# A change to a kernel

A Trainium2 kernel in raw Bass. Each change is traced through the code before it is run; then its result is given, and at the end why.

## The inputs

From the reference program:

~~~python
D_MODEL = 1024
BATCH = 1
SEQ = 256
DEPTH = 2
CTX_LEN = 256
GRID_W = 64
HEAD_DIM = 64
N_Q_HEADS = 8
N_KV_HEADS = 2
GQA_GROUP = N_Q_HEADS // N_KV_HEADS
Q_WIDTH = N_Q_HEADS * HEAD_DIM
KV_WIDTH = N_KV_HEADS * HEAD_DIM
CONV_WIDTH = D_MODEL - Q_WIDTH
CONV_KERNEL = 31
IN_COLS = Q_WIDTH + 2 * KV_WIDTH + 2 * CONV_WIDTH
Q_BLOCK = 128
ROPE_THETA = 10000.0
ATTN_SCALE = HEAD_DIM ** -0.5
PEER_HEADS = 8
PEER_KEYS = 128
PEER_N = PEER_KEYS * PEER_KEYS
PEER_QDIM = 128
PEER_HALF = PEER_QDIM // 2
PEER_TOPK = 16
PEER_CHUNK = 128
EPS = 1e-6
DEPTH_2 = 1
D_MIX = D_MODEL
D_ATTN = D_MIX // 2
N_Q_HEADS_2 = D_ATTN // HEAD_DIM
Q_PER_KV = N_Q_HEADS_2 // N_KV_HEADS
WINDOW = 128
BLOCK = WINDOW
D_SSM = D_MIX - D_ATTN
SSM_GROUP = 16
N_SSM_GROUPS = D_SSM // SSM_GROUP
STATE = 64
D_KV = N_KV_HEADS * HEAD_DIM
D_IN = D_ATTN + 2 * D_KV + D_SSM
D_FF = ((8 * D_MODEL // 3 + 127) // 128) * 128
N_MOD = 9
_drawn_inputs = setup_inputs
def setup_inputs(seed=0):
    out = dict(first_inputs(seed))
    for name, value in second_inputs(seed + 1).items():
        if name != "x":
            out[name + "_2"] = value
    return out
def setup_inputs(seed=0):
    import zlib
    import numpy as np
    out = dict(_drawn_inputs(seed))
    spreads = {}
    factors = {'q_gain': 8.0,
     'k_gain': 8.0,
     'conv_b': 3.409,
     'ln_g': 4.512,
     'ln_b': 4.835,
     'beta_attn': 4.75,
     'beta_conv': 4.914,
     'final_g': 2.85,
     'g_pre_ff1_2': 5.216,
     'g_post_ff1_2': 7.48,
     'g_pre_mix_2': 3.383,
     'g_post_mix_2': 12.21,
     'attn_sinks_2': 16.012,
     'ssm_a_re_2': 64.0,
     'ssm_a_im_2': 36.12,
     'ssm_log_step_2': 44.72,
     'ssm_b_re_2': 51.664,
     'ssm_b_im_2': 58.36,
     'ssm_c_re_2': 57.12,
     'ssm_c_im_2': 53.408,
     'ssm_b_glu_2': 39.808,
     'g_attn_out_2': 23.726,
     'g_ssm_out_2': 26.055,
     'g_pre_ff2_2': 5.677,
     'g_post_ff2_2': 26.998}
    for name, (base, spread) in spreads.items():
        noise = np.random.default_rng([zlib.crc32(name.encode()), seed]).standard_normal(out[name].shape)
        drawn = base * np.exp(spread * noise) if base else spread * noise
        out[name] = __import__('jax').numpy.asarray(drawn.astype(out[name].dtype))
    for name, factor in factors.items():
        out[name] = (out[name] * factor).astype(out[name].dtype)
    return out
~~~

## The kernel

This version passes the check below. Parts that the changes do not touch are left out, as marked.

~~~python
from contextlib import ExitStack
import numpy as np
import concourse.bass as bass
from concourse import mybir
F32 = mybir.dt.float32
F32R = mybir.dt.float32r
U32 = mybir.dt.uint32
ALU = mybir.AluOpType
ACT = mybir.ActivationFunctionType
AX = mybir.AxisListType
RING = 4
SLOT = 2048
AREA = 16300
EPS = 1e-6
FILL_A = (3, 3)
FILL_B = (5, 6)
FILL_C = (5, 6)
FILL_W = (2, 3)
TWO_PI = 6.283185307179586
VEC = {}
def _layout():
    n = 0
    for l in range(2):
        for name, w in (("b_mod", 48), ("q_gain", 1), ("k_gain", 1), ("conv_w", 124), ("conv_b", 4),
                        ("ln_g", 4), ("ln_b", 4), ("beta_attn", 4), ("beta_conv", 4)):
            VEC[f"{name}{l}"] = (n, w)
            n += w
    for name, w in (("c", 8), ("c_ctx", 8), ("c2", 8), ("final_g", 8), ("b_ada", 72), ("pre1", 8), ("post1", 8),
                    ("prem", 8), ("postm", 8), ("pre2", 8), ("post2", 8), ("ssm_d", 4), ("b_glu", 4), ("g_attn", 4),
                    ("g_ssm", 4), ("a_re", 16), ("a_im", 16), ("log_step", 16), ("sinks", 8)):
        VEC[name] = (n, w)
        n += w
    VEC["n"] = n
_layout()
CON = {}
def _con_layout():
    n = 0
    for name, w in (("ones", 128), ("blk", 128), ("ident", 128), ("rot", 128), ("cos", 256), ("sin", 256),
                    ("iota", 128), ("eps", 2), ("sel", 2)):
        CON[name] = (n, w)
        n += w
    CON["n"] = n
_con_layout()
class Program:
    def __init__(self, nc, ctx):
        self.nc, self.ctx = nc, ctx
        self.queue = {e: [] for e in ("pe", "act", "dve", "pool", "sp")}
        self.count = {e: 0 for e in self.queue}
        self.sem = {e: ctx.enter_context(nc.semaphore(f"done_{e}")) for e in self.queue}
        self.seen = {e: {} for e in self.queue}
        self.held = {}
    def new_sem(self, name):
        self.sem[name] = self.ctx.enter_context(self.nc.semaphore(name))
        self.count[name] = 0
        return name
    def wait(self, e, waits):
        todo = [waits]
        while todo:
            w = todo.pop()
            if w is None:
# ... lines 61 to 64 left out
            s, v = w
            if self.seen[e].get(s, 0) < v:
                self.seen[e][s] = v
                self.queue[e].append((s, v))
    def put(self, e, make, *waits):
        self.wait(e, list(waits) + [self.held.pop(e, None)])
        self.count[e] += 1
        self.queue[e].append((make, e, 1))
        return (e, self.count[e])
    def dma(self, e, sem, out, in_, *waits):
        self.wait(e, list(waits) + [self.held.pop(e, None)])
        self.count[sem] += 16
        self.queue[e].append((lambda eng: eng.dma_start(out, in_), sem, 16))
        return (sem, self.count[sem])
    def last(self, e):
        return (e, self.count[e])
    def phase(self, engines=("pe", "act", "dve")):
        now = [self.last(e) for e in engines]
        for e in list(engines) + ["pool"]:
            self.held[e] = [self.held.get(e), now]
    def emit(self, e, eng):
        for item in self.queue[e]:
            if len(item) == 2:
                eng.wait_ge(self.sem[item[0]], item[1])
            else:
                make, s, by = item
                make(eng).then_inc(self.sem[s], by)
def build(nc, A, out):
    with ExitStack() as ctx:
        _build(nc, ctx, A, out)
def _build(nc, ctx, A, out):
    pr = Program(nc, ctx)
    def sb(name, n):
        return ctx.enter_context(nc.sbuf_tensor(name, [128, n], F32))
    XT = sb("xT", 4096).rearrange("p (k t) -> p k t", k=8)
    fr = ctx.enter_context(nc.sbuf_tensor("fr", [128, 16384], F32R))
    HRs = [fr[:, 0:8192].rearrange("p (s k t) -> p s k t", s=2, k=8)]
    SR = [fr[:, 8192 + 2048 * i:8192 + 2048 * i + 2048].rearrange("p (s n) -> p s n", s=2) for i in range(2)]
    AG = [fr[:, 12288 + 2048 * i:12288 + 2048 * i + 2048].rearrange("p (s a t) -> p s a t", s=2, a=2) for i in range(2)]
    ACC = sb("acc", 4096).rearrange("p (k t) -> p k t", k=8)
# ... lines 105 to 109 left out
    ringt = sb("ring", RING * SLOT)
    area = sb("area", AREA)
    PS = [ctx.enter_context(nc.psum_tensor(f"ps{i}", [128, 512], F32)) for i in range(8)]
    scratch = nc.dram_tensor("w_scratch", (16, 128, 32, 128), F32, kind="Internal").ap()
    gscratch = nc.dram_tensor("g_scratch", (128, 128, 512), F32, kind="Internal").ap()
    def C(name):
        o, w = CON[name]
        return con[:, o:o + w]
    def V(name, j=None, w=1):
        o, n = VEC[name]
        return vec[:, o:o + n] if j is None else vec[:, o + j:o + j + w]
    MOD = [mods[:, 96 * l:96 * l + 96].rearrange("p (m s) -> p m s", s=2) for l in range(2)]
    ADA = mods[:, 192:264]
    bank_free = [None] * 8
    bank_next = [0]
    kept = set()
    def bank():
        while bank_next[0] % 8 in kept:
            bank_next[0] += 1
        b = bank_next[0] % 8
        bank_next[0] += 1
        return b
    pieces = []
    class Piece:
        def __init__(self, src, n):
            self.n = len(pieces)
            self.src, self.size = src, n
            self.release = None
            self.slot = self.n % RING
            self.ap = ringt[:, self.slot * SLOT:self.slot * SLOT + n]
            self.here = (slot_sem[self.slot], 16 * (self.n // RING + 1))
            pieces.append(self)
    slot_sem = [pr.new_sem(f"slot{i}") for i in range(RING)]
    def weight(w, c0, cols):
        k = w.shape[0] // 128
        src = w.rearrange("(k p) m -> p k m", p=128)[:, :, c0:c0 + cols]
        p = Piece(src, k * cols)
        p.w = p.ap.rearrange("p (k m) -> p k m", k=k)
        return p
    def mm(b, parts, *waits, first=True):
        def make(eng):
            for o, pairs in parts:
                for n, (lhs, rhs) in enumerate(pairs):
                    ins = eng.matmul(o, lhs, rhs, start=(n == 0), stop=(n == len(pairs) - 1))
            return ins
        return pr.put("pe", make, bank_free[b] if first else None, *waits)
    def tp(b, parts, *waits):
        def make(eng):
            for o, i in parts:
                ins = eng.transpose(o, i, C("ident"))
            return ins
        return pr.put("pe", make, bank_free[b], *waits)
    def act(o, i, f, *waits, **kw):
        return pr.put("act", lambda e: e.activation(o, i, f, **kw), *waits)
    def tt(o, a, b, op, *waits, e="dve"):
        return pr.put(e, lambda g: g.tensor_tensor(o, a, b, op), *waits)
    def ts(o, a, s1, s2, op0, op1, *waits, e="dve"):
        if op1 is None:
            return pr.put(e, lambda g: g.tensor_scalar(o, a, s1, None, op0), *waits)
        return pr.put(e, lambda g: g.tensor_scalar(o, a, s1, s2, op0, op1), *waits)
    def stt(o, a, s, b, op0, op1, *waits):
        return pr.put("dve", lambda g: g.scalar_tensor_tensor(out=o, in0=a, scalar=s, in1=b, op0=op0, op1=op1), *waits)
    def cp(o, i, *waits, e="dve"):
        if e == "act":
            return pr.put(e, lambda g: g.copy(o, i), *waits)
        return pr.put(e, lambda g: g.tensor_copy(o, i), *waits)
    M, AD, SU = ALU.mult, ALU.add, ALU.subtract
    def two_parts(hi, lo, x, *waits):
        t = cp(hi, x, *waits, e="act")
        return tt(lo, x, hi.bitcast(F32), SU, t, *waits)
    slot_free = [None] * 4
    slot_next = [0]
    def take_slot():
        i = slot_next[0] % len(SR)
        slot_next[0] += 1
        return i
    def split(x, shape, *waits):
        i = take_slot()
        t = two_parts(SR[i][:, 0, :], SR[i][:, 1, :], x, slot_free[i], *waits)
        v = [SR[i][:, s, :].rearrange("p (k m) -> p k m", k=shape) for s in range(2)]
        return i, v, t
    def three(lhs, rhs, terms):
        return [(lhs(a, k), rhs(b, k)) for k in terms for a, b in ((0, 0), (0, 1), (1, 0))]
    def project_all(w, order, T, t_in, take, lo=0, K=8):
        todo = []
        for c0 in order:
            cols = min(256, w.shape[1] - c0)
            todo.append((c0, cols))
        made = []
        def ahead():
            if todo:
                c0, cols = todo.pop(0)
                p = weight(w, c0, cols)
                for i in range(cols // 128):
                    made.append((c0 // 128 + i, p, i))
        pending = None
        while True:
            if not made:
                ahead()
            nxt = None
            if made:
                m, p, i = made.pop(0)
                x = p.w[:, :, 128 * i:128 * i + 128]
                sl = take_slot()
                hi = SR[sl][:, 0, :].rearrange("p (k m) -> p k m", k=8)
                lw = SR[sl][:, 1, :].rearrange("p (k m) -> p k m", k=8)
                t = two_parts(hi, lw, x, slot_free[sl], p.here)
                p.release = [t, pr.last("act")]
                nxt = (m, sl, (hi, lw), t)
            if pending is not None:
                m, sl, v, t = pending
                b = bank()
                t = mm(b, [(PS[b][:, 0:T - lo], three(lambda a, k: v[a][:, k, :], lambda c, k: HRs[0][:, c, k, lo:T],
                                                      range(8)))], t_in, t)
                slot_free[sl] = t
                take(m, b, t)
            if nxt is None:
                break
            pending = nxt
    class Lay:
        def __init__(self, base=0):
            self.at = base
        def take(self, n):
            v = area[:, self.at:self.at + n]
            self.at += n
            assert self.at <= AREA, self.at
            return v
# ... lines 237 to 239 left out
    t_x = pr.dma("act", s_x, XT, A["xT"].rearrange("(k p) t -> p k t", p=128))
    SC = scs[:, 0:256].rearrange("p (k s) -> p k s", s=32)
# ... lines 242 to 247 left out
    row_next = [0]
    def mod_vectors(w, c0, n, rhs, bias, dst, width, got):
        for j in range(n // 2):
            p = weight(w, 128 * c0 + 256 * j, 256)
            b = bank()
            def rows(eng, p=p, b=b):
                for i in range(2):
                    for q in range(4):
                        k = 2 * q + i
                        ins = eng.matmul(PS[b][32 * q:32 * q + 32, 0:256], rhs(k), p.w[:, k, :], start=(i == 0),
                                         stop=(i == 1))
                return ins
# ... lines 260 to 278 left out
        yield
    def mod_layer(l, c0, n, got):
        return mod_vectors(A["w_mod"][l], c0, n, lambda k: SC[:, k, :],
                           V(f"b_mod{l}", c0, n).unsqueeze(2).to_broadcast([128, n, 2]), MOD[l][:, c0:c0 + n, :], 2, got)
    def ada_layer(got):
        return mod_vectors(A["w_ada"], 0, 72, lambda k: SC2[:, k, :], V("b_ada"), ADA, 1, got)
    later = []
    def some(n):
        while n > 0 and later:
            if next(later[0], "end") == "end":
                later.pop(0)
                continue
            n -= 1
    def inverse_root(src, chunks, T, sq, rstd, n, eps_col, *waits, lhs="ones"):
        ts_sq = []
        for k in range(chunks):
            ts_sq.append(act(sq(k), src(k), ACT.Square, *waits))
        b = bank()
        t = mm(b, [(PS[b][:, 0:T], [(C(lhs), sq(k)) for k in range(chunks)])], ts_sq[-1], t_con)
        t = act(rstd, PS[b][:, 0:T], ACT.Sqrt, t, pr.last("dve"), scale=1.0 / n, bias=C("eps")[:, eps_col:eps_col + 1])
        bank_free[b] = t
        return pr.put("dve", lambda g: g.reciprocal(rstd, rstd), t)
    def add1(v):
        return ts(v, v, 1.0, None, AD, None, pr.last("dve"))
    def modulated(streams, T, mult_of, add_of, rstd, *waits, gain=None):
        t = inverse_root(lambda k: XT[:, k, 0:T], 8, T, lambda k: ACC[:, k, 0:T], rstd[:, 0:T], 1024, 0,
                         t_x, pr.last("dve"), pr.last("pe"))
# ... lines 306 to 314 left out
        for k in range(8):
            for s, (a, z) in streams:
                done[k] = ts(ACC[:, k, a:z], ACC[:, k, a:z], mult_of(k, s), add_of(k, s), M, AD, done[k], *waits)
        for k in range(8):
            t2 = two_parts(HRs[0][:, 0, k, 0:T], HRs[0][:, 1, k, 0:T], ACC[:, k, 0:T], done[k])
        return t2
    BOTH = [(0, (0, 256)), (1, (256, 512))]
    def attend(q, kT, vtok, dest, lay, tiles, q0, sinks, bias, t_in, side=lambda: None):
        W_ = 128 * max(len(k) for k in tiles)
# ... lines 324 to 332 left out
        def scores(n):
# ... lines 334 to 336 left out
            N = 128 * len(keys)
# ... lines 338 to 341 left out
            S = PS[b][:, 0:N]
            P = P3[n % 3][:, 0:N]
# ... lines 344 to 359 left out
        def turn(n):
# ... lines 361 to 363 left out
            PT = PT2[kv]
# ... lines 365 to 376 left out
        def values(i, kv):
            base = 64 * kv
            PT = PT2[kv]
# ... lines 380 to 398 left out
        LAG = 2
        for n in range(len(todo) + LAG + 1):
            if n < len(todo):
                scores(n)
            side()
            if 0 <= n - LAG < len(todo):
                turn(n - LAG)
            m = n - LAG - 1
            if m >= 0 and todo[m][2] == nq - 1:
                t = values(todo[m][0], todo[m][1])
        return t
    def merged(parts_of, T, beta, sq, rstd, t_ins):
        for half in range(2):
            t = inverse_root(lambda k: parts_of(half, k), 4, T, lambda k: sq[:, 4 * half + k, 0:T],
                             rstd[:, 0:T], 512, 0, t_ins[half], pr.last("pe"))
            ds = []
            for k in range(4):
                o = parts_of(half, k)
                ds.append(stt(o, o, beta(half, k), rstd[:, 0:T], M, M, t))
            for k in range(4):
                t = two_parts(HRs[0][:, 0, 4 * half + k, 0:T], HRs[0][:, 1, 4 * half + k, 0:T], parts_of(half, k), ds[k])
        return t
    def mixer(l):
        last = l == 1
        T = 512
        Tq = 256 if last else 512
        streams_q = BOTH[:1] if last else BOTH
        lay = Lay()
        q = lay.take(2048).rearrange("p (k t) -> p k t", k=4)
        kk = lay.take(512)
        vT = lay.take(512)
        vtok = lay.take(512).rearrange("p (c d) -> p c d", c=4)
        gp = lay.take(4 * 2 * 286).rearrange("p (c s t) -> p c s t", c=4, s=2)
        y = lay.take(2048).rearrange("p (k t) -> p k t", k=4)
        OT = lay.take(2048).rearrange("p (k t) -> p k t", k=4)
        rstd = lay.take(512)
        tmps = [lay.take(512) for _ in range(4)]
        t = modulated(BOTH, 512, lambda k, s: MOD[l][:, 8 + k, s:s + 1], lambda k, s: MOD[l][:, k, s:s + 1], rstd,
                      mod1[l])
        t_h = [t]
        W = A["w_in"][l]
        t_ms = pr.put("pool", lambda g: g.memset(gp, 0.0))
        got = {}
        def take_qk(m, b, t):
            o = q[:, m, 0:Tq] if m < 4 else kk[:, :] if m == 4 else vT[:, :]
            t = cp(o, PS[b][:, 0:Tq if m < 4 else 512], t, e="act")
            bank_free[b] = t
            got[m] = t
        project_all(W, [0, 256], Tq, t_h, take_qk)
        project_all(W, [512], 512, t_h, take_qk)
        t_q, t_v = got[3], got[5]
        b = bank()
        t = tp(b, [(PS[b][:, 128 * c:128 * c + 128], vT[:, 128 * c:128 * c + 128]) for c in range(4)], t_v)
        t_vt = cp(vtok, PS[b][:, :].rearrange("p (c d) -> p c d", c=4), t, e="act")
        bank_free[b] = t_vt
        sgs = {}
        def take_u(m, b, t):
            if m >= 10:
                sg = tmps[m % 2][:, 0:Tq]
                t = act(sg, PS[b][:, 0:Tq], ACT.Sigmoid, t, sgs.get(("free", m % 2)))
                sgs[m - 10] = (sg, t)
                bank_free[b] = t
            else:
                i = m - 6
                sg, t1 = sgs[i]
                for s, (a, z) in streams_q:
                    got["g"] = tt(gp[:, i, s, 15:271], PS[b][:, a:z], sg[:, a:z], M, t, t1, t_ms)
                sgs[("free", m % 2)] = got["g"]
                bank_free[b] = got["g"]
        project_all(W, [1280, 768, 1536, 1024], Tq, t_h, take_u)
        t_g = got["g"]
        for i in range(5):
            X = q[:, i, 0:Tq] if i < 4 else kk[:, :]
            TT = Tq if i < 4 else 512
            gain = V(f"q_gain{l}" if i < 4 else f"k_gain{l}")
            t1 = act(tmps[2][:, 0:TT], X, ACT.Square, pr.last("pe"))
            b = bank()
            t1 = mm(b, [(PS[b][:, 0:TT], [(C("blk"), tmps[2][:, 0:TT])])], t1)
            t1 = act(tmps[3][:, 0:TT], PS[b][:, 0:TT], ACT.Sqrt, t1, pr.last("dve"), scale=1.0 / 64, bias=C("eps")[:, 0:1])
            bank_free[b] = t1
            t1 = pr.put("dve", lambda g, TT=TT: g.reciprocal(tmps[3][:, 0:TT], tmps[3][:, 0:TT]), t1)
            t1 = stt(X, X, gain, tmps[3][:, 0:TT], M, M, t1)
            b = bank()
            t2 = mm(b, [(PS[b][:, 0:256], [(C("rot"), X[:, 0:256])])], t1)
            t3 = tt(tmps[0][:, 0:256], PS[b][:, 0:256], C("sin"), M, t2)
            bank_free[b] = t3
            t3 = tt(X[:, 0:256], X[:, 0:256], C("cos"), M, t2)
            t_qk = tt(X[:, 0:256], X[:, 0:256], tmps[0][:, 0:256], AD, t3)
        t_conv = {}
        def taps():
            for j in range(31):
                for i in range(4):
                    w = V(f"conv_w{l}", 31 * i + j)
                    for_s = gp[:, i, 0:len(streams_q), j:j + 256]
                    o = y[:, i, 0:Tq].rearrange("p (s t) -> p s t", t=256)
                    if j == 0:
                        t_conv[i] = ts(o, for_s, w, V(f"conv_b{l}", i), M, AD, t_g)
                    else:
                        t_conv[i] = stt(o, for_s, w, o, M, AD, t_conv[i])
                    yield
        tap = taps()
        def side(n=4 if not last else 8):
            for _ in range(n):
                next(tap, None)
            some(2)
        lay_a = Lay(lay.at)
        t_in = [t_qk, t_vt]
        t_o = attend(q, kk, vtok, lambda i: OT[:, i, 0:256], lay_a, [[0, 1, 2, 3]] * 2, 0, None, None, t_in, side)
        if not last:
            lay_a = Lay(lay.at)
            pr.phase(("pe", "act", "dve"))
            t_o = attend(q, kk, vtok, lambda i: OT[:, i, 256:512], lay_a, [[2, 3]] * 2, 256, None, None, t_in, side)
        for _ in tap:
            pass
        t_y = list(t_conv.values())
        b = bank()
        t = mm(b, [(PS[b][:, 0:Tq], [(C("ones"), y[:, k, 0:Tq]) for k in range(4)])], t_y)
        mu = tmps[0][:, 0:Tq]
        t = ts(mu, PS[b][:, 0:Tq], 1.0 / 512, None, M, None, t)
        bank_free[b] = t
        for k in range(4):
            t1 = tt(y[:, k, 0:Tq], y[:, k, 0:Tq], mu, SU, t)
        t = inverse_root(lambda k: y[:, k, 0:Tq], 4, Tq, lambda k: ACC[:, k, 0:Tq], rstd[:, 0:Tq], 512, 1, t1)
        for k in range(4):
            t1 = stt(y[:, k, 0:Tq], y[:, k, 0:Tq], V(f"ln_g{l}", k), rstd[:, 0:Tq], M, M, t)
            t_c = act(y[:, k, 0:Tq], y[:, k, 0:Tq], ACT.Silu, t1, bias=V(f"ln_b{l}", k))
        t = merged(lambda h, k: (OT if h == 0 else y)[:, k, 0:Tq], Tq,
                   lambda h, k: V(f"beta_attn{l}" if h == 0 else f"beta_conv{l}", k), ACC, rstd, [t_o, t_c])
        def take_o(m, b, t):
            for s, (a, z) in streams_q:
                t2 = stt(XT[:, m, a:z], PS[b][:, a:z], MOD[l][:, 16 + m, s:s + 1], XT[:, m, a:z], M, AD, t, mod2[l])
            bank_free[b] = t2
        project_all(A["w_o"][l], [0, 256, 512, 768], Tq, t, take_o)
        pr.phase()
    s_wst = [pr.new_sem(f"s_wst{i}") for i in range(2)]
# ... lines 534 to 537 left out
    def peer(l):
        T = 256 if l == 1 else 512
        if l == 1:
            HRs[0] = fr[:, 0:4096].rearrange("p (s k t) -> p s k t", s=2, k=8)
            for i in range(2):
                SR.append(fr[:, 4096 + 2048 * i:4096 + 2048 * i + 2048].rearrange("p (s n) -> p s n", s=2))
                slot_free[2 + i] = pr.last("pe")
        nt = T // 128
        streams = BOTH[:1] if l == 1 else BOTH
        lay = Lay()
        GS = [lay.take(512) for _ in range(2)]
# ... lines 549 to 552 left out
        SW = [lay.take(256) for _ in range(4)]
        TS_ = lay.take(256).rearrange("p (h r) -> p h r", r=16)
        TI = lay.take(256).bitcast(U32).rearrange("p (h r) -> p h r", r=16)
# ... lines 556 to 561 left out
        OH = lay.take(8 * 256).rearrange("p (h c q j) -> p h c q j", h=2, c=2, q=4)
        stage = [ACC[:, 4 * i:4 * i + 4, :].rearrange("p k t -> p (k t)") for i in range(2)]
        keys = lay.take(1024).rearrange("p (h k) -> p h k", h=8)
        t_h = modulated(streams, T, lambda k, s: MOD[l][:, 32 + k, s:s + 1], lambda k, s: MOD[l][:, 24 + k, s:s + 1],
                        rstd, mod2[l])
        got = {}
        def take_q(m, b, t):
            t = cp(qT[:, m, 0:T], PS[b][:, 0:T], t, e="act")
            bank_free[b] = t
            got["q"] = t
        some(100)
        project_all(A["peer_wq"][l], [0, 256, 512, 768], T, t_h, take_q)
        t_q = got["q"]
        pk = Piece(A["keysT"][l], 1024)
        t_keys = cp(keys, pk.ap.rearrange("p (h k) -> p h k", h=8), pk.here, e="act")
        pk.release = t_keys
        u_piece = {}
        u_made = {}
        def u_split(a):
            if a % 2 == 0:
                u_piece[a // 2] = Piece(A["peer_uT"][l, a // 2], 2048)
            p = u_piece[a // 2]
            u_made[a] = split(p.ap[:, 1024 * (a % 2):1024 * (a % 2) + 1024], 8, p.here)
            p.release = [u_made[a][2], pr.last("act")]
        def u_high(a):
            if a % 2 == 0:
                u_piece[a // 2] = Piece(A["peer_uT"][l, a // 2], 2048)
            p = u_piece[a // 2]
            i = take_slot()
            x = p.ap[:, 1024 * (a % 2):1024 * (a % 2) + 1024]
            u_made[a] = (i, x, cp(SR[i][:, 0, :], x, slot_free[i], p.here, e="act"))
        def u_low(a):
            i, x, t = u_made[a]
            p = u_piece[a // 2]
            t = tt(SR[i][:, 1, :], x, SR[i][:, 0, :].bitcast(F32), SU, t, p.here)
            p.release = [t, pr.last("act")]
            u_made[a] = (i, [SR[i][:, s, :].rearrange("p (k m) -> p k m", k=8) for s in range(2)], t)
        def u_product(a, steps):
            i, v, t = u_made.pop(a)
            b = bank()
            kept.add(b)
            pairs = three(lambda s, k: v[s][:, k, :], lambda s, k: HRs[0][:, s, k, 0:T], range(8))
            per = -(-len(pairs) // steps)
            for n in range(0, len(pairs), per):
                def make(eng, n=n):
                    for m in range(n, min(n + per, len(pairs))):
                        ins = eng.matmul(PS[b][:, 0:T], pairs[m][0], pairs[m][1], start=(m == 0),
                                         stop=(m == len(pairs) - 1))
                    return ins
                t = pr.put("pe", make, t, t_h, bank_free[b])
                yield None
            kept.discard(b)
            slot_free[i] = t
            yield (b, t)
        spilled = {}
        gs_free = [None, None]
        def spill(a, b, t):
            g = GS[a % 2][:, 0:T]
            t = act(g, PS[b][:, 0:T], ACT.Gelu, t, gs_free[a % 2])
            bank_free[b] = t
            spilled[a] = gs_free[a % 2] = pr.dma("pool", s_gst[a % 2], gscratch[a, :, 0:T], g, t)
        def early():
            u_split(0)
            a = 0
            while a in u_made:
                more = a < 125 and not ending
                for n, got_ in enumerate(u_product(a, 4)):
                    if got_ is None:
                        if n == 0 and more:
                            u_high(a + 1)
                        if n == 2 and more:
                            u_low(a + 1)
                        yield
                b, t = got_
                spill(a, b, t)
                a += 1
                yield
            while True:
                yield
        ending = []
        filling = early()
        def fill(n):
            for _ in range(n):
                next(filling)
        stage_free = [None, None]
        t_stored = []
# ... lines 648 to 652 left out
        def best16(sets):
            def each(f, waits):
                return [pr.put("dve", f(*x), w) for x, w in zip(sets, waits)]
            w0 = [x[4] for x in sets]
            t = each(lambda S, W, v, i, _: lambda g: g.max(v[:, 0:8], S), w0)
            t1 = each(lambda S, W, v, i, _: lambda g: g.match_replace(W, v[:, 0:8], S, -3.0e38), t)
            t = each(lambda S, W, v, i, _: lambda g: g.max_index(i[:, 0:8], v[:, 0:8], S), t)
            t2 = each(lambda S, W, v, i, _: lambda g: g.max(v[:, 8:16], W), t1)
            return each(lambda S, W, v, i, _: lambda g: g.max_index(i[:, 8:16], v[:, 8:16], W), t2)
        for tt_ in range(nt):
# ... lines 663 to 711 left out
            t = tp(b, [(PS[b][:, 128 * j:128 * j + 128], X) for j, X in enumerate((I1, I2, WW))], t5)
            t_i = cp(iT[:, :, 128 * tt_:128 * tt_ + 128], PS[b][:, 0:384].rearrange("p (c t) -> p c t", c=3), t)
            bank_free[b] = t_i
            fill(FILL_C[l])
            for tb in range(8):
                st = stage[n_st % 2]
                sv = st.rearrange("p (a t) -> p a t", t=16)
                for qd in range(4):
# ... lines 720 to 723 left out
                    for j in range(4):
                        t = ts(OH[:, half, 1, j, :], C("iota"), iT[:, 0, tok + j:tok + j + 1],
                               iT[:, 2, tok + j:tok + j + 1], ALU.is_equal, M)
                    b = bank()
                    t = mm(b, [(PS[b][:, 128 * j:128 * j + 128], [(OH[:, half, 0, j, :], OH[:, half, 1, j, :])])
                               for j in range(4)], t)
                    oh_free[half] = t
                    quad += 1
                    t = cp(sv[:, :, 4 * qd:4 * qd + 4], PS[b][:, :].rearrange("p (t a) -> p a t", t=4), t,
                           stage_free[n_st % 2], t_h, e="act")
                    bank_free[b] = t
                    fill(FILL_W[l])
                tbn = 8 * tt_ + tb
                t = pr.dma("pool", s_wst[n_st % 2], scratch[:, :, tbn, :].rearrange("g b x -> b g x"),
                           st.rearrange("p (g x) -> p g x", g=16), t, scratch_read[0])
                stage_free[n_st % 2] = t
                t_stored.append(t)
                n_st += 1
        ending.append(True)
        while u_made or kept:
            fill(1)
        if len(spilled) % 2:
            u_split(len(spilled))
            for got_ in u_product(len(spilled), 1):
                pass
            spill(len(spilled), *got_)
        na = len(spilled)
        pr.phase()
        now = [stage_free[0], stage_free[1]]
        lay = Lay(base)
        WG = [lay.take(4096) for _ in range(2)]
        GL = [lay.take(1024).rearrange("p (a t) -> p a t", a=2) for _ in range(2)]
        ntb = T // 16
        w_read = [now, now]
        a_free = [now, now]
        gl_free = [now, now]
        t_w, t_a, vp, t_gl = {}, {}, {}, {}
        yb = []
        if l == 1:
            yb = [bank() for _ in range(4)]
            kept.update(yb)
        t_acc = None
        def load_w(g8):
            if g8 < 16:
                t_w[g8] = pr.dma("pool", s_wrd[g8 % 2], WG[g8 % 2][:, 0:8 * T].rearrange("p (b x) -> p b x", x=128),
                                 scratch[g8, :, 0:ntb, :], w_read[g8 % 2], t_stored)
                scratch_read[0] = t_w[g8]
        def load_g(g):
            if 2 * g < na:
                n = min(2, na - 2 * g)
                t_gl[g] = pr.dma("pool", s_grd[g % 2], GL[g % 2][:, 0:n, 0:T],
                                 gscratch[2 * g:2 * g + n, :, 0:T].rearrange("a b t -> b a t"), gl_free[g % 2],
                                 [spilled[x] for x in range(2 * g, 2 * g + n)], pr.last("dve"))
        def weigh(a, b, t):
            g, j = a // 2, a % 2
            x = GL[g % 2][:, j, 0:T]
            if b is not None:
                t = act(x, PS[b][:, 0:T], ACT.Gelu, t, gl_free[g % 2])
                bank_free[b] = t
            wv = WG[(a // 8) % 2][:, 0:8 * T].rearrange("p (b a t) -> p a b t", a=8, t=16)[:, a % 8]
            t = tt(x.rearrange("p (b t) -> p b t", t=16), x.rearrange("p (b t) -> p b t", t=16), wv, M, t,
                   t_w[a // 8])
            w_read[(a // 8) % 2] = t
            t = two_parts(AG[g % 2][:, 0, j, 0:T], AG[g % 2][:, 1, j, 0:T], x, t, a_free[g % 2])
            t_a[a] = t
            gl_free[g % 2] = t
        units = []
        for g in range(65):
            if g < 64:
                for a in (2 * g, 2 * g + 1):
                    units.append(("u", a))
            if g >= 1:
                units += [("v", g - 1, 0), ("v", g - 1, 1)]
        def prepare(u):
            if u[0] == "u":
                if u[1] >= na and u[1] not in u_made:
                    u_split(u[1])
            else:
                g, mh = u[1], u[2]
                if mh == 0:
                    p = Piece(A["peer_v"][l].rearrange("(g a b) d -> g b a d", g=64, a=2)[g], 2048)
                    vp[g] = p
                p = vp[g]
                src = p.ap.rearrange("p (a d) -> p a d", a=2)[:, :, 512 * mh:512 * mh + 512]
                sl = take_slot()
                v = [SR[sl][:, s, :].rearrange("p (a d) -> p a d", a=2) for s in range(2)]
                t = two_parts(v[0], v[1], src, slot_free[sl], p.here)
                p.release = [t, pr.last("act")]
                vp[(g, mh)] = (sl, v, t)
        load_w(0)
        load_w(1)
        load_g(0)
        load_g(1)
        work = [u for u in units if u[0] == "v" or u[1] >= na]
        loaded = iter(u for u in units)
        prepare(work[0])
        n = 0
        for u in units:
            if u[0] == "u" and u[1] < na:
                weigh(u[1], None, t_gl[u[1] // 2])
            else:
                if n + 1 < len(work):
                    prepare(work[n + 1])
                n += 1
            if u[0] == "u":
                a = u[1]
                if a >= na:
                    for got_ in u_product(a, 1):
                        pass
                    weigh(a, *got_)
                if a % 8 == 7:
                    load_w(a // 8 + 2)
                if a % 2 == 1 and a >= 3:
                    load_g(a // 2 + 1)
            else:
                g, mh = u[1], u[2]
                sl, v, tv = vp[(g, mh)]
                for mi in range(4):
                    m = 4 * mh + mi
                    pairs = three(lambda s, a: v[s][:, a, 128 * mi:128 * mi + 128],
                                  lambda s, a: AG[g % 2][:, s, a, 0:T], range(2))
                    if l == 1:
                        o = PS[yb[m // 2]][:, 256 * (m % 2):256 * (m % 2) + 256]
                        def make(eng, o=o, pairs=pairs, g=g, m=m):
                            for n_, (x, y_) in enumerate(pairs):
                                ins = eng.matmul(o, x, y_, start=(g == 0 and n_ == 0 and m % 2 == 0),
                                                 stop=(g == 63 and n_ == 5 and m % 2 == 1), skip_group_check=True)
                            return ins
                        t = pr.put("pe", make, tv, t_a[2 * g + 1], bank_free[yb[m // 2]] if g == 0 else None)
                    else:
                        b = bank()
                        t = mm(b, [(PS[b][:, 0:T], pairs)], tv, t_a[2 * g + 1])
                        if g == 0:
                            t_acc = cp(ACC[:, m, 0:T], PS[b][:, 0:T], t, now)
                        else:
                            t_acc = tt(ACC[:, m, 0:T], ACC[:, m, 0:T], PS[b][:, 0:T], AD, t)
                        bank_free[b] = t_acc
                slot_free[sl] = t
                a_free[g % 2] = t
        for m in range(8):
            for s, (a, z) in streams:
                src = PS[yb[m // 2]][:, 256 * (m % 2):256 * (m % 2) + 256] if l == 1 else ACC[:, m, a:z]
                t2 = stt(XT[:, m, a:z], src, MOD[l][:, 40 + m, s:s + 1], XT[:, m, a:z], M, AD,
                         t if l == 1 else t_acc)
        for b in yb:
            kept.discard(b)
            bank_free[b] = t2
        pr.phase()
    mod1, mod2, ada_ready = [[], []], [[], []], []
    def plus_one(l, a, got):
        got.append(ts(MOD[l][:, a:a + 8, :], MOD[l][:, a:a + 8, :], 1.0, None, AD, None, got[-1]))
    def plus_one_later(l, a, got):
        plus_one(l, a, got)
        yield
    later.append(mod_layer(0, 0, 16, mod1[0]))
    some(100)
    plus_one(0, 8, mod1[0])
# ... lines 881 to 892 left out
    for j in (1, 4, 7):
        t_ada = ts(ADA[:, 8 * j:8 * j + 8], ADA[:, 8 * j:8 * j + 8], 1.0, None, AD, None, t_ada)
    pr.held["dve"] = [pr.held.get("dve"), t_ada]
    lay = Lay()
    rstd = lay.take(256)
    t = inverse_root(lambda k: XT[:, k, 0:256], 8, 256, lambda k: ACC[:, k, 0:256], rstd, 1024, 0, pr.last("dve"))
    for k in range(8):
        t = stt(XT[:, k, 0:256], XT[:, k, 0:256], V("final_g", k), rstd, M, M, t)
    sqb = area[:, AREA - 2048:AREA].rearrange("p (k t) -> p k t", k=8)
    def add_normed(src, gain, gate, factor, rstd, t_in):
        t = inverse_root(lambda k: src[:, k, 0:256], 8, 256, lambda k: sqb[:, k, :], rstd, 1024, 0, t_in,
                         pr.last("pe"))
        if factor != 1.0:
            t = ts(rstd, rstd, factor, None, M, None, t)
        for k in range(8):
            t1 = stt(src[:, k, 0:256], src[:, k, 0:256], V(gain, k), rstd, M, M, t)
            t2 = stt(XT[:, k, 0:256], src[:, k, 0:256], ADA[:, 8 * gate + k:8 * gate + k + 1], XT[:, k, 0:256],
                     M, AD, t1)
        pr.phase()
        return t2
    X1 = [(0, (0, 256))]
    def feed_forward(n, j0):
        lay = Lay()
        rstd = lay.take(256)
        F = lay.take(22 * 256).rearrange("p (m t) -> p m t", m=22)
        sg = [lay.take(256) for _ in range(2)]
        t_h = modulated(X1, 256, lambda k, s: ADA[:, 8 * (j0 + 1) + k:8 * (j0 + 1) + k + 1],
                        lambda k, s: ADA[:, 8 * j0 + k:8 * j0 + k + 1], rstd, gain=lambda k: V(f"pre{n}", k))
# ... lines 921 to 923 left out
        def finish(m, bg, tg, bu, tu):
            t1 = act(sg[m % 2], PS[bg][:, 0:256], ACT.Silu, tg, tf[0])
            bank_free[bg] = t1
            tf[0] = tt(F[:, m, :], sg[m % 2], PS[bu][:, 0:256], M, t1, tu)
            bank_free[bu] = tf[0]
        def take_gate(m, b, t):
            pend.append((m, b, t))
        def take_up(m, b, t):
            m_, bg, tg = pend.pop(0)
            assert m_ == m
            finish(m, bg, tg, b, t)
# ... lines 935 to 961 left out
        for m in range(8):
            b = bank()
            for kh in range(2):
# ... lines 965 to 967 left out
                p.w = p.ap.rearrange("p (k m) -> p k m", k=11)
                def make(eng, p=p, kh=kh, b=b):
                    for k in range(11):
                        ins = eng.matmul(PS[b][:, 0:256], p.w[:, k, :], F[:, 11 * kh + k, :],
                                         start=(kh == 0 and k == 0), stop=(kh == 1 and k == 10))
                    return ins
# ... lines 974 to 982 left out
    OT = lay.take(2048).rearrange("p (k t) -> p k t", k=8)
    base = lay.at
    q = lay.take(1024).rearrange("p (k t) -> p k t", k=4)
    kk = lay.take(256)
# ... lines 987 to 989 left out
    t_h = modulated(X1, 256, lambda k, s: ADA[:, 32 + k:33 + k], lambda k, s: ADA[:, 24 + k:25 + k], rstd,
                    gain=lambda k: V("prem", k))
    got2 = {}
    def take_p(m, b, t):
        o = q[:, m, :] if m < 4 else kk if m == 4 else vT if m == 5 else uT[:, m - 6, :]
        got2["p"] = cp(o, PS[b][:, 0:256], t, e="act")
        bank_free[b] = got2["p"]
# ... lines 997 to 1001 left out
    bank_free[b] = t_vt
    pb = Piece(A["alibi"], 2048)
    al = pb.ap.rearrange("p (h k) -> p h k", h=8)
    lay = Lay(base_a)
    pr.wait("dve", pb.here)
    t_o = attend(q, kk, vtok, lambda i: OT[:, i, :], lay, [[0], [0, 1]], 0,
                 lambda h: V("sinks", h), lambda h, qt, N: al[:, h, 256 - N:256], [t_p, t_vt])
    pb.release = pr.last("dve")
    pr.phase()
    lay = Lay(base)
    EC = lay.take(4096).rearrange("p (i t) -> p i t", i=16)
    ES = lay.take(4096).rearrange("p (i t) -> p i t", i=16)
# ... lines 1014 to 1019 left out
    BT = [lay.take(512).rearrange("p (c m) -> p c m", c=4) for _ in range(2)]
    CB = [lay.take(512).rearrange("p (i h) -> p i h", i=16) for _ in range(2)]
    keep = lay.at
    BB = [lay.take(512).rearrange("p (i h) -> p i h", i=16) for _ in range(2)]
# ... lines 1024 to 1026 left out
    D = lambda: pr.last("dve")
# ... lines 1028 to 1033 left out
    HI, MID, LO = 6.28125, 0.0019350051879882812, 3.019916e-07
# ... lines 1035 to 1064 left out
    for X in BB + CB:
        t = pr.put("dve", lambda e, X=X: e.memset(X, 0.0), t)
    def blocks(dst, src, t, scale=None):
        for s in range(2):
            t0 = ts(dst[64 * s:64 * s + 64, :, 16 * s:16 * s + 16], src[64 * s:64 * s + 64], scale or 1.0, None, M, None, t)
        return t0
# ... lines 1071 to 1080 left out
    pbc.release = t
    for s in range(2):
        b = bank()
        t1 = tp(b, [(PS[b][:, 128 * c:128 * c + 128], BB[s][:, 4 * c:4 * c + 4, :].rearrange("p i h -> p (i h)"))
                    for c in range(4)], t)
        t1 = cp(BT[s], PS[b][:, :].rearrange("p (c m) -> p c m", c=4), t1, e="act")
        bank_free[b] = t1
# ... lines 1088 to 1097 left out
        t1 = tt(a, s0, sN, M, t)
        t2 = tt(bb, s0, cN, M, t)
        t3 = tt(c1, c0, cN, M, t)
# ... lines 1101 to 1108 left out
    ZA = [lay2.take(512).rearrange("p (s t) -> p s t", s=2) for _ in range(2)]
    ZB = [lay2.take(512).rearrange("p (s t) -> p s t", s=2) for _ in range(2)]
    ZS = [T1[:, 512 * i:512 * i + 512].rearrange("p (s t) -> p s t", s=2) for i in range(2)]
    XS = [T2[:, 512 * i:512 * i + 512].rearrange("p (s t) -> p s t", s=2) for i in range(2)]
# ... lines 1113 to 1126 left out
        t1 = tt(a, bu, cB, M, t, D())
        for s in range(2):
            t2 = tt(bb_[:, s, :], bu[:, 1 - s, :], ES[:, i, :], M, t)
        bank_free[b] = t2
        tt(a[:, 0, :], a[:, 0, :], bb_[:, 0, :], AD, t2)
        t2 = tt(a[:, 1, :], a[:, 1, :], bb_[:, 1, :], SU, t2)
# ... lines 1133 to 1165 left out
    def take_w(m, b, t):
        got2["w"] = cp(ACC[:, m, 0:256], PS[b][:, 0:256], t, e="act")
        bank_free[b] = got2["w"]
    project_all(A["w_out"], [0, 256, 512, 768], 256, t, take_w)
    t2 = got2["w"]
# ... lines 1171 to 1181 left out
        got = pr.dma("sp", slot_sem[p.slot], dst, p.src, prev)
        assert got == p.here
    block = ctx.enter_context(nc.Block())
    @block.sync
    def _(eng):
        pr.emit("sp", eng)
    @block.tensor
    def _(eng):
        pr.emit("pe", eng)
    @block.scalar
    def _(eng):
        pr.emit("act", eng)
    @block.vector
    def _(eng):
        pr.emit("dve", eng)
    @block.gpsimd
    def _(eng):
        pr.emit("pool", eng)
def constants():
    con = np.zeros((128, CON["n"]), np.float32)
    def put(name, a):
        o, w = CON[name]
        con[:, o:o + w] = a
# ... lines 1205 to 1208 left out
    rot = np.zeros((128, 128), np.float32)
# ... lines 1210 to 1219 left out
    cos, sin = np.cos(ang).astype(np.float32), np.sin(ang).astype(np.float32)
# ... lines 1221 to 1233 left out
def kernel(**inputs):
    import concourse.bacc as bacc
    from concourse.bass_utils import run_bass_kernel_spmd
    I = {k: np.asarray(v) for k, v in inputs.items()}
    def cols(v):
        return v.reshape(-1, 128).T
    def heads(v):
        return v.reshape((2, 4, 64) + v.shape[1:]).swapaxes(0, 1).reshape(v.shape)
# ... lines 1242 to 1257 left out
    def in_cols(w):
        return np.concatenate([w[:, 0:512].reshape(-1, 2, 4, 64).swapaxes(1, 2).reshape(-1, 512), w[:, 512:]], 1)
    def out_rows(w):
        return np.concatenate([heads(w[0:512]), w[512:]], 0)
# ... lines 1262 to 1281 left out
    A = {k: nc.dram_tensor(f"in_{k}", v.shape, mybir.dt.from_np(v.dtype), kind="ExternalInput").ap()
         for k, v in arrays.items()}
    out = nc.dram_tensor("out_T", (1024, 256), F32, kind="ExternalOutput").ap()
# ... lines 1285 to 1288 left out
~~~

## The check

Each version is built for the chip and then run in the instruction-level simulator with its race detector on. The run must end, and the outputs must be finite and agree with the reference within bounds. A version can fail by a data race, a semaphore race, a deadlock, NaN or inf, wrong values, a read of memory that it has not written, or a refusal by the build. The simulator fills memory that was never written with NaN and refuses most reads of bytes that still belong to an earlier tile. The race detector takes semaphore waits and drains, with what follows from them, as order. Queue order serves between TensorE's matmuls and transposes, except in the row-tile case below; on another engine it does not order a compute instruction's write after an earlier compute instruction's read, whatever the distance. It also counts as data races, when nothing orders them, two engines on one PSUM bank and 32-partition quadrant, reads included; two matmuls from different row tiles of one tiling mode into one bank and quadrant; and two Pool instructions in which different Q7 cores both read or both write the same 16 partitions, the cores being counted from each operand's start partition. A wait on an engine's compute instruction covers its earlier compute instructions. Most reads of SBUF or PSUM bytes last written under another tensor's name are refused, padding included.

## Change 1, to the kernel above

~~~diff
--- before.py
+++ after.py
@@ -12,10 +12,10 @@
 SLOT = 2048
 AREA = 16300
 EPS = 1e-6
-FILL_A = (3, 3)
-FILL_B = (5, 6)
-FILL_C = (5, 6)
-FILL_W = (2, 3)
+FILL_A = (5, 5)
+FILL_B = (9, 9)
+FILL_C = (7, 7)
+FILL_W = (1, 1)
 TWO_PI = 6.283185307179586
 VEC = {}
 def _layout():
@@ -452,6 +452,35 @@
         t_vt = cp(vtok, PS[b][:, :].rearrange("p (c d) -> p c d", c=4), t, e="act")
         bank_free[b] = t_vt
         sgs = {}
+        def turned():
+            sizes = [Tq] * 4 + [512]
+            X = [q[:, i, 0:Tq] for i in range(4)] + [kk[:, :]]
+            gains = [V(f"q_gain{l}")] * 4 + [V(f"k_gain{l}")]
+            sq, rs, rot = y[:, 0:2, :], y[:, 2:4, :], OT[:, 0, 0:256]
+            t_sq, t_x, sq_free, rs_free = {}, {}, {}, {}
+            for n in range(7):
+                if n < 5:
+                    t_sq[n] = act(sq[:, n % 2, 0:sizes[n]], X[n], ACT.Square, [got.get(min(n, 3)), got[4]], sq_free.get(n - 2))
+                if 0 <= n - 1 < 5:
+                    i, TT = n - 1, sizes[n - 1]
+                    b = bank()
+                    t = mm(b, [(PS[b][:, 0:TT], [(C("blk"), sq[:, i % 2, 0:TT])])], t_sq[i])
+                    sq_free[i] = t
+                    r_ = rs[:, i % 2, 0:TT]
+                    t = act(r_, PS[b][:, 0:TT], ACT.Sqrt, t, rs_free.get(i - 2), scale=1.0 / 64, bias=C("eps")[:, 0:1])
+                    bank_free[b] = t
+                    t = pr.put("dve", lambda g, r_=r_: g.reciprocal(r_, r_), t)
+                    t_x[i] = rs_free[i] = stt(X[i], X[i], gains[i], r_, M, M, t)
+                if n >= 2:
+                    i = n - 2
+                    b = bank()
+                    t = mm(b, [(PS[b][:, 0:256], [(C("rot"), X[i][:, 0:256])])], t_x[i])
+                    t3 = tt(rot, PS[b][:, 0:256], C("sin"), M, t, got.get("qk"))
+                    bank_free[b] = t3
+                    t3 = tt(X[i][:, 0:256], X[i][:, 0:256], C("cos"), M, t)
+                    got["qk"] = tt(X[i][:, 0:256], X[i][:, 0:256], rot, AD, t3)
+                yield
+        turning = turned()
         def take_u(m, b, t):
             if m >= 10:
                 sg = tmps[m % 2][:, 0:Tq]
@@ -465,25 +494,13 @@
                     got["g"] = tt(gp[:, i, s, 15:271], PS[b][:, a:z], sg[:, a:z], M, t, t1, t_ms)
                 sgs[("free", m % 2)] = got["g"]
                 bank_free[b] = got["g"]
-        project_all(W, [1280, 768, 1536, 1024], Tq, t_h, take_u)
-        t_g = got["g"]
-        for i in range(5):
-            X = q[:, i, 0:Tq] if i < 4 else kk[:, :]
-            TT = Tq if i < 4 else 512
-            gain = V(f"q_gain{l}" if i < 4 else f"k_gain{l}")
-            t1 = act(tmps[2][:, 0:TT], X, ACT.Square, pr.last("pe"))
-            b = bank()
-            t1 = mm(b, [(PS[b][:, 0:TT], [(C("blk"), tmps[2][:, 0:TT])])], t1)
-            t1 = act(tmps[3][:, 0:TT], PS[b][:, 0:TT], ACT.Sqrt, t1, pr.last("dve"), scale=1.0 / 64, bias=C("eps")[:, 0:1])
-            bank_free[b] = t1
-            t1 = pr.put("dve", lambda g, TT=TT: g.reciprocal(tmps[3][:, 0:TT], tmps[3][:, 0:TT]), t1)
-            t1 = stt(X, X, gain, tmps[3][:, 0:TT], M, M, t1)
-            b = bank()
-            t2 = mm(b, [(PS[b][:, 0:256], [(C("rot"), X[:, 0:256])])], t1)
-            t3 = tt(tmps[0][:, 0:256], PS[b][:, 0:256], C("sin"), M, t2)
-            bank_free[b] = t3
-            t3 = tt(X[:, 0:256], X[:, 0:256], C("cos"), M, t2)
-            t_qk = tt(X[:, 0:256], X[:, 0:256], tmps[0][:, 0:256], AD, t3)
+        def take_u_and_turn(m, b, t):
+            take_u(m, b, t)
+            next(turning, None)
+        project_all(W, [1280, 768, 1536, 1024], Tq, t_h, take_u_and_turn)
+        for _ in turning:
+            pass
+        t_g, t_qk = got["g"], got["qk"]
         t_conv = {}
         def taps():
             for j in range(31):
@@ -492,7 +509,7 @@
                     for_s = gp[:, i, 0:len(streams_q), j:j + 256]
                     o = y[:, i, 0:Tq].rearrange("p (s t) -> p s t", t=256)
                     if j == 0:
-                        t_conv[i] = ts(o, for_s, w, V(f"conv_b{l}", i), M, AD, t_g)
+                        t_conv[i] = ts(o, for_s, w, V(f"conv_b{l}", i), M, AD, t_g, t_qk)
                     else:
                         t_conv[i] = stt(o, for_s, w, o, M, AD, t_conv[i])
                     yield
@@ -582,7 +599,7 @@
                 u_piece[a // 2] = Piece(A["peer_uT"][l, a // 2], 2048)
             p = u_piece[a // 2]
             u_made[a] = split(p.ap[:, 1024 * (a % 2):1024 * (a % 2) + 1024], 8, p.here)
-            p.release = [u_made[a][2], pr.last("act")]
+            p.release = [p.release, u_made[a][2], pr.last("act")]
         def u_high(a):
             if a % 2 == 0:
                 u_piece[a // 2] = Piece(A["peer_uT"][l, a // 2], 2048)
@@ -593,8 +610,8 @@
         def u_low(a):
             i, x, t = u_made[a]
             p = u_piece[a // 2]
-            t = tt(SR[i][:, 1, :], x, SR[i][:, 0, :].bitcast(F32), SU, t, p.here)
-            p.release = [t, pr.last("act")]
+            t = tt(SR[i][:, 1, :], x, SR[i][:, 0, :].bitcast(F32), SU, t, p.here, e="pool")
+            p.release = [p.release, t, pr.last("act")]
             u_made[a] = (i, [SR[i][:, s, :].rearrange("p (k m) -> p k m", k=8) for s in range(2)], t)
         def u_product(a, steps):
             i, v, t = u_made.pop(a)
@@ -763,6 +780,10 @@
             yb = [bank() for _ in range(4)]
             kept.update(yb)
         t_acc = None
+        acc_there = {}
+        held = max(na // 2 - 1, 0) if l == 0 else 0
+        while bank_next[0] % 8:
+            bank_next[0] += 1
         def load_w(g8):
             if g8 < 16:
                 t_w[g8] = pr.dma("pool", s_wrd[g8 % 2], WG[g8 % 2][:, 0:8 * T].rearrange("p (b x) -> p b x", x=128),
@@ -815,15 +836,16 @@
         load_g(0)
         load_g(1)
         work = [u for u in units if u[0] == "v" or u[1] >= na]
-        loaded = iter(u for u in units)
-        prepare(work[0])
+        ahead = 1 if l == 0 else 2
+        for u in work[:ahead]:
+            prepare(u)
         n = 0
         for u in units:
             if u[0] == "u" and u[1] < na:
                 weigh(u[1], None, t_gl[u[1] // 2])
             else:
-                if n + 1 < len(work):
-                    prepare(work[n + 1])
+                if n + ahead < len(work):
+                    prepare(work[n + ahead])
                 n += 1
             if u[0] == "u":
                 a = u[1]
@@ -850,13 +872,24 @@
                                                  stop=(g == 63 and n_ == 5 and m % 2 == 1), skip_group_check=True)
                             return ins
                         t = pr.put("pe", make, tv, t_a[2 * g + 1], bank_free[yb[m // 2]] if g == 0 else None)
+                    elif g < held:
+                        def make(eng, m=m, pairs=pairs, g=g):
+                            for n_, (x, y_) in enumerate(pairs):
+                                ins = eng.matmul(PS[m][:, 0:T], x, y_, start=(g == 0 and n_ == 0),
+                                                 stop=(g == held - 1 and n_ == 5), skip_group_check=True)
+                            return ins
+                        t = pr.put("pe", make, tv, t_a[2 * g + 1], bank_free[m] if g == 0 else None)
+                        if g == held - 1:
+                            bank_free[m] = t_acc = cp(ACC[:, m, 0:T], PS[m][:, 0:T], t, now,
+                                                      e="act" if m % 2 else "dve")
+                            acc_there[m] = t_acc
                     else:
                         b = bank()
                         t = mm(b, [(PS[b][:, 0:T], pairs)], tv, t_a[2 * g + 1])
                         if g == 0:
                             t_acc = cp(ACC[:, m, 0:T], PS[b][:, 0:T], t, now)
                         else:
-                            t_acc = tt(ACC[:, m, 0:T], ACC[:, m, 0:T], PS[b][:, 0:T], AD, t)
+                            t_acc = tt(ACC[:, m, 0:T], ACC[:, m, 0:T], PS[b][:, 0:T], AD, t, acc_there.get(m))
                         bank_free[b] = t_acc
                 slot_free[sl] = t
                 a_free[g % 2] = t
~~~

### Trace

1. The hunks in order.
   - FILL constants: the number of background steps changes, and with it `na`.
   - `turned()`: query/key normalisation as a generator with scratch in `y[:, 0:2]`, `y[:, 2:4]` and `OT[:, 0, 0:256]`, one bank per product.
   - `take_u_and_turn`: interleaves it with the u projection; the old loop on `tmps[0]`, `[2]`, `[3]` goes.
   - `taps`: adds `t_qk` to the j == 0 wait.
   - `u_split`/`u_low`: `p.release` accumulates; the low part moves to Pool.
   - Peer tail: `held`, `acc_there`, `bank_next` rounded up to a multiple of 8.
   - `prepare`: runs 1 or 2 units ahead.
   - Products for g < `held` accumulate in `PS[0..7]`, then are copied to ACC by ACT or DVE.

2. FILL. `early` takes five `next` calls per product: four None yields and one after `spill`. `more = a < 125 and not ending` caps the spilled count at 126. At `ending`, a product begun with `more` true still makes a+1 by both `u_high` and `u_low`; the next has `more` false. The odd count is repaired by `u_split(len(spilled))`. So `na` is even and at most 126, inside `gscratch`'s 128.

3. `turned`, n = 0. Does Square read finished data? It waits `got[0]` and `got[4]`; both projections have issued all of m = 0..5, so the keys exist. It writes `sq[:, 0]`. At n = 1, `sq[:, 1]` is written, the block product for i = 0 waits `t_sq[0]`, Sqrt waits it and `rs_free.get(-2)` = None, the reciprocal waits Sqrt, and `stt` waits the reciprocal. At n = 2, Square rewrites `sq[:, 0]` after `sq_free[0]`, the PE reader. At n = 3, Sqrt for i = 2 rewrites `rs[:, 0]` after `rs_free[0]`, the DVE `stt` that read it. The removed `pr.last("pe")` and `pr.last("dve")` waits are replaced exactly.

4. X in place. The `stt` write of X[i] follows Square's read through reciprocal, Sqrt, product and `t_sq`. The rot product waits `t_x[i]`; the cos multiply writes X after `t`, that product. `rot` is written after `got.get("qk")`, the add that last read it. The add waits the cos multiply, and a wait on a DVE instruction covers the earlier sine multiply.

5. Trips: `project_all` over four column starts calls `take` eight times; the generator has seven yields, so the loop afterwards has nothing left to drain. At n = 6, i = 4 (kk) gets its rotation, so `got["qk"]` is the last DVE add. Banks taken in the callback each get `bank_free` set before the next call, and `take_u` has released its own bank by then or at its read. `r_` is bound as a default, so the late-run lambda sees the right one.

6. Does scratch in `y` collide with the taps? The j == 0 `ts` waits `t_g, t_qk`. `t_qk` follows `stt` i = 4, its Sqrt, and its block product, hence earlier ACT and PE work on `y`. Before `turned`, `y` holds the previous phase's bytes; `pr.phase` holds ACT, DVE and PE on it. `tmps[0]` as `mu`: its write waits a product of `y`, which follows the taps and so `t_g`, the last `sg` reader.

7. `OT[:, 0, 0:256]` is later an attention output. `t_in` contains `t_qk`; the lines in scores that use it are partly left out, but the q and kk operands need it.

8. `u_low` on Pool. Operands are ring and `SR` tiles, all SBUF and starting at partition 0, so each Q7 core keeps its own 16 partitions. The Trainium skill's GPSIMD page forbids only PSUM here and allows elementwise work. Output dtype stays F32R, as DVE wrote it. The wait is `t` (ACT high copy, itself after `slot_free[i]`) and `p.here`. The product waits the Pool token, which carries the ACT copy with it. `slot_free[i]` is the last PE product, so later writers follow Pool's write too.

9. Ring reuse with two engines. For piece 0: `u_split(0)` gives a DVE token, then `u_low(1)` gives a Pool token. Would the DVE read be lost? `p.release = [p.release, t, pr.last("act")]` keeps both. The odd repair split adds a DVE token to a piece Pool read, also kept. The list is nested, as other waits already are. `pr.phase` records no Pool token, yet Pool's compute touches only ring and `SR`, each guarded by these tokens.

10. Could Pool's queue lock up? `spill(a)` waits Gelu, which waits product a, whose low part was queued earlier on Pool. `u_low(a+2)` comes later. Every token is made before its waiter. The exception is the sync queue's refill, which waits the piece four back; its two halves are read before a piece four later is consumed. No cycle.

11. PSUM accumulation, l = 0, e.g. na = 60: `held` = 29. Unit order is u(2g), u(2g+1), v(g-1). v(28) follows u58 and u59, both below `na`, so no `bank()` call occurs during g = 0..28; `prepare` takes none. At na = 126, `held` = 62 and v(61) follows u124, u125. With na = 2, `held` = 0 and the old path runs. T = 512 fills one bank per m, `start` is set only on g == 0's first matmul, so no other group clears a bank's bits. g == 0 waits `bank_free[m]`.

12. Handover. At g = `held` - 1, `cp` waits the product and `now`, the stage reads of ACC by DMA; odd m on ACT, even on DVE, in different banks. `bank_free[m]` is that copy, and the next user waits it. The first `tt` on ACC waits `acc_there.get(m)`, closing the ACT write to DVE read. Final `t_acc` is from g = 63, on DVE. `held` is not rebound before emission.

13. `bank_next` rounding only skips numbers; at l = 1 the four kept banks are still skipped by `bank()`.

14. `ahead` = 2 at l = 1 with four `SR` slots: unit n+2 takes the slot of n-2, whose `slot_free` was set when n-2 was issued. Units n, n+1, n+2 hold three distinct slots. Pieces are created in consumption order and released at their split. At l = 0, `ahead` = 1 with two slots is the old pattern.

15. Weighing: no fault was found. The riskiest new access is ACC's first add on DVE after an ACT copy, closed by `acc_there.get(m)`; next is the ring refill behind Pool's read, closed by the accumulated `p.release`. The forecast is a pass, with residual doubt over the lines left out in attend and the Pool write of F32R.

Verdict before the run: it passes the check (chance of passing: 87 in 100).

### Result

The version passed the check.

## Why change 1 passed

A near version failed with a data race:

~~~text
RaceCondition: Single-core race (core 0)
READ(ring) without proper synchronization with prior op WRITE(ring) that updates slot0 to 432, but this READ only waited on slot0 >= 416. The prior op is SDMA packets on HWDGE queue of SP (qSPDynamicHW) engines 0,1,2,3,4,5,6,7,8,9,10,11,12,13,14,15 (#104 on engine 0).
Prior Instruction I-273 :  SP DMACopy wait:S[done_pool]>=2 out=[dt.float32@ring_set:[[8192, 128], [1, 2048]]] in=[dt.float32@in_peer_uT_set+1048576:[[2048, 128], [1, 2048]]] queue=qSPDynamicHW mode=Copy oob_is_err=True cce_op=AluOpType.bypass single_packet=False ant_dge_precooked=True  update:S[slot0]+=16
[cut]
~~~

From that version to this one:

~~~diff
--- before.py
+++ after.py
@@ -600,5 +600,5 @@
             p = u_piece[a // 2]
             u_made[a] = split(p.ap[:, 1024 * (a % 2):1024 * (a % 2) + 1024], 8, p.here)
-            p.release = [u_made[a][2], pr.last("act")]
+            p.release = [p.release, u_made[a][2], pr.last("act")]
         def u_high(a):
             if a % 2 == 0:
@@ -612,5 +612,5 @@
             p = u_piece[a // 2]
             t = tt(SR[i][:, 1, :], x, SR[i][:, 0, :].bitcast(F32), SU, t, p.here, e="pool")
-            p.release = [t, pr.last("act")]
+            p.release = [p.release, t, pr.last("act")]
             u_made[a] = (i, [SR[i][:, s, :].rearrange("p (k m) -> p k m", k=8) for s in range(2)], t)
         def u_product(a, steps):
~~~

The easiest place to break was ring reuse in `peer`, once `u_low` runs on Pool. The first u piece is read by `u_split(0)` on ACT and DVE, then by `u_high(1)` on ACT and `u_low(1)` on Pool. Before the change `u_low` ran on DVE, so its later DVE token also covered the DVE subtraction of `u_split(0)`. On Pool it does not. `p.release = [p.release, t, pr.last("act")]` keeps the earlier DVE token.

The near version has `p.release = [t, pr.last("act")]`, which drops it. Its message fits. I-273 loads `in_peer_uT_set+1048576`, and 1048576 / (128 × 2048) = 4, so it is u piece 4, which reuses piece 0's slot. It prints the wait `S[done_pool]>=2`: for layer 0 the `gp` memset is Pool's count 1 and `u_low(1)` is count 2. The read waited only for `slot0 >= 416`, while the refill raises the semaphore to 432, one fill later. That read is likely the DVE subtraction of `u_split(0)`; the message is cut and does not name its instruction.

The deciding rule, from the check's text and from the code: a wait on one engine's compute instruction covers that engine's earlier compute instructions, and another engine's only where a chain of waits reaches them; no such chain leads from `u_low(1)` to the DVE subtraction of `u_split(0)`.

On a chip. No chip run of this version is shown, and a pass in the simulator leaves that open.

The trace in hindsight. The forecast was right. Step 9 decided it: it names the DVE token of `u_split(0)`, the Pool token of `u_low(1)` and the nested list that keeps both. One side claim there is false: "Pool's compute touches only ring and `SR`". Pool also runs `g.memset(gp, 0.0)` on the area; the multiply that writes `gp` waits for it through `t_ms`. Step 10 rested on the left-out lines that build the sync queue's refill, and step 7 on partly left-out attention lines. The pass settles, for the simulator, the doubts about those lines and about Pool writing the F32R tile.

To carry a release over when one of several readers of a ring buffer moves to another engine, check that the buffer's release still covers every engine that read it, by a token of its own or by a chain of waits, since the last reader's token may no longer cover the others.
